# A change to a kernel

A Trainium2 kernel in Tile. Each change is traced through the code before it is run; then its result is given, and at the end why.

## The inputs

From the reference program:

~~~python
D_MODEL = 2048
BATCH = 1
SEQ = 256
DEPTH = 1
MEM_LEN = 256
ATT_HEADS = 8
HEAD_DIM = 128
ATT_WIDTH = ATT_HEADS * HEAD_DIM
IDX_HEADS = 16
IDX_DIM = 64
TOPK_MAX = 256
Q_BLOCK = 128
POOL_WINDOWS = (2, 4, 8, 16)
N_POOL = len(POOL_WINDOWS)
POOL_GROUP = 128
POOL_WIDTH = N_POOL * POOL_GROUP
MEM_HEADS = 4
MEM_WIDTH = MEM_HEADS * HEAD_DIM
N_BRANCH = 3
D_FF = 5632
ALPHA = (2 * DEPTH) ** 0.25
BETA = (8 * DEPTH) ** -0.25
LN_EPS = 1e-5
SPLIT_SIZES = (ATT_WIDTH, ATT_WIDTH, ATT_WIDTH, IDX_HEADS * IDX_DIM, IDX_DIM, IDX_HEADS, POOL_WIDTH, MEM_WIDTH, N_BRANCH * D_MODEL)
SPLIT_IDX = tuple(int(v) for v in np.cumsum(SPLIT_SIZES)[:-1])
D_IN = int(sum(SPLIT_SIZES))
kernel_name = "hybrid_dsa_pool_mem_macaron_deepnorm"
f32 = jnp.float32
_drawn_inputs = setup_inputs
def setup_inputs(seed: int = 0) -> dict:
    key = jax.random.key(seed)
    ks = jax.random.split(key, 21)
    L, D = DEPTH, D_MODEL
    def n(k, shape, scale):
        return jax.random.normal(k, shape, jnp.float32) * scale
    return {
        "x": n(ks[0], (BATCH, SEQ, D), 1.0),
        "mem": n(ks[1], (BATCH, MEM_LEN, D), 1.0),
        "w_ffn1_up": n(ks[2], (L, D, 2 * D_FF), D ** -0.5),
        "w_ffn1_down": n(ks[3], (L, D_FF, D), BETA * D_FF ** -0.5),
        "ln1_g": 1.0 + n(ks[4], (L, D), 0.02),
        "ln1_b": n(ks[5], (L, D), 0.02),
        "w_in": n(ks[6], (L, D, D_IN), D ** -0.5),
        "b_gate": n(ks[7], (L, N_BRANCH * D), 0.1),
        "w_mem_kv": n(ks[8], (L, D, 2 * MEM_WIDTH), D ** -0.5),
        "w_pool": n(ks[9], (L, N_POOL, POOL_GROUP, POOL_GROUP), POOL_GROUP ** -0.5),
        "pool_scale": 1.0 + n(ks[10], (L, POOL_WIDTH), 0.02),
        "w_br_att": n(ks[11], (L, ATT_WIDTH, D), ATT_WIDTH ** -0.5),
        "w_br_pool": n(ks[12], (L, POOL_WIDTH, D), POOL_WIDTH ** -0.5),
        "w_br_mem": n(ks[13], (L, MEM_WIDTH, D), MEM_WIDTH ** -0.5),
        "w_out": n(ks[14], (L, D, D), BETA * D ** -0.5),
        "ln2_g": 1.0 + n(ks[15], (L, D), 0.02),
        "ln2_b": n(ks[16], (L, D), 0.02),
        "w_ffn2_up": n(ks[17], (L, D, 2 * D_FF), D ** -0.5),
        "w_ffn2_down": n(ks[18], (L, D_FF, D), BETA * D_FF ** -0.5),
        "ln3_g": 1.0 + n(ks[19], (L, D), 0.02),
        "ln3_b": n(ks[20], (L, D), 0.02),
    }
def setup_inputs(seed=0):
    import zlib
    import numpy as np
    out = dict(_drawn_inputs(seed))
    spreads = {}
    factors = {'b_gate': 5.65,
     'pool_scale': 166.624,
     'ln2_g': 2.717,
     'ln2_b': 2.872,
     'ln3_g': 24.785,
     'ln3_b': 24.433,
     'mem': 4.005,
     'ln1_b': 3.775,
     'w_mem_kv': 3.942,
     'w_br_mem': 3.864,
     'w_br_att': 6.968}
    for name, (base, spread) in spreads.items():
        noise = np.random.default_rng([zlib.crc32(name.encode()), seed]).standard_normal(out[name].shape)
        drawn = base * np.exp(spread * noise) if base else spread * noise
        out[name] = __import__('jax').numpy.asarray(drawn.astype(out[name].dtype))
    for name, factor in factors.items():
        out[name] = (out[name] * factor).astype(out[name].dtype)
    return out
~~~

## The kernel

This version passes the check below. Parts that the changes do not touch are left out, as marked.

~~~python
from contextlib import ExitStack, nullcontext
import numpy as np
import concourse.bass as bass
import concourse.tile as tile
from concourse import mybir
from concourse._compat import with_exitstack
F32 = mybir.dt.float32
F32R = mybir.dt.float32r
AF = mybir.ActivationFunctionType
ALU = mybir.AluOpType
AX = mybir.AxisListType
PSUM = bass.MemoryType.PSUM
DRAM = bass.MemoryType.DRAM
P = 128
SEQ = 256
D_MODEL = 2048
D_FF = 5632
KD = D_MODEL // P
KF = D_FF // P
NFF = D_FF // 512
ND = D_MODEL // 512
ATT_HEADS = 8
IDX_HEADS = 16
MEM_HEADS = 4
TOPK = 64
WINDOWS = (2, 4, 8, 16)
ALPHA = 2.0 ** 0.25
EPS = 1e-5
SCALE = P ** -0.5
BIG = 1e38
TAKEN = -3e38
W_CHUNKS = dict(q=(0, 1), k=(2, 3), v=(4, 5), qi=(6, 7), u=(8,), qm=(9,))
GL0 = 10
PAGES = dict(pg=22, gt=6)
TMPS = 8
HIDDEN = ((0, 4), (4, 8), (8, NFF))
class Layer:
    def __init__(self, ctx, tc):
        self.tc, self.nc = tc, tc.nc
        pool = lambda name, **kw: ctx.enter_context(tc.tile_pool(name=name, bufs=1, **kw))
        self.sb = pool("sb")
        self.ps = pool("ps", space=PSUM)
        self.dram = pool("dram", space=DRAM)
        self.n = 0
        self.waiting = []
    def after_mark(self):
        return self.tc.issue_after(self.mark.ins)
    def later(self, stages):
        self.waiting.append(stages)
    def tick(self):
        while self.waiting:
            if next(self.waiting[0], self) is not self:
                return True
            self.waiting.pop(0)
        return False
    def drain(self):
        while self.tick():
            pass
    def tile(self, tag, shape, dt=F32, bufs=1):
        self.n += 1
        return self.sb.tile(shape, dt, name=f"{tag}_{self.n}", tag=tag, bufs=bufs)
    def page(self, dt=F32, tag="pg"):
        return self.tile(tag, [P, 1024], dt, PAGES[tag])
    def pages(self, n, dt=F32R, tags=()):
        return [self.page(dt, tags[i] if i < len(tags) else "pg") for i in range(n)]
    def tmp(self, shape=(P, 512), dt=F32):
        return self.tile("tmp", list(shape), dt, TMPS)
    def acc(self):
        self.n += 1
        return self.ps.tile([P, 512], F32, name=f"acc_{self.n}", tag="ps", bufs=8)
    def tr(self):
        self.n += 1
        return self.ps.tile([P, 512], F32, name=f"tr_{self.n}", tag="ps", bufs=8)
    def split(self, h, l, src):
        self.nc.scalar.copy(h, src)
        self.nc.vector.tensor_sub(l, src, h.bitcast(F32))
    def split_scaled(self, h, l, src, scale):
        self.nc.scalar.activation(h, src, AF.Copy, scale=scale)
        self.nc.vector.scalar_tensor_tensor(l, src, scale, h.bitcast(F32), op0=ALU.mult, op1=ALU.subtract)
    def raw(self, shape=(P, 2, 512)):
        return self.tile("raw", list(shape), F32, 9)
    def load_half(self, src, i):
        raw = self.raw()
        self.nc.sync.dma_start(raw, src[:, 2 * i:2 * i + 2, :])
        return raw
    def halves(self, raw, paged=False):
        if paged:
            h, l = (self.page(F32R).rearrange("p (k n) -> p k n", k=2) for _ in range(2))
        else:
            h = self.tile("wh", [P, 2, 512], F32R, 4)
            l = self.tile("wl", [P, 2, 512], F32R, 4)
        self.split(h, l, raw)
        return h, l
    def load_w(self, src, paged=False, cut=None):
        out = []
        for i in range(2):
            if cut is None:
                out.append(self.halves(self.load_half(src, i), paged))
                continue
            raw = self.raw()
            h = self.tile("wh", [P, 2, 512], F32R, 4)
            l = self.tile("wl", [P, 2, 512], F32R, 4)
            for k in range(2):
                cut(2 * i + k)
                self.nc.sync.dma_start(raw[:, k, :], src[:, 2 * i + k, :])
                self.split(h[:, k, :], l[:, k, :], raw[:, k, :])
            out.append((h, l))
        return out
    def behind(self, ins):
        return nullcontext() if ins is None else self.tc.issue_after(ins.ins)
    def gemm(self, act, w, groups, head=0, tail=0, before=None, cut=None):
        nc = self.nc
        accs = [self.acc(), self.acc()]
        kts = 4 * groups
        def step(tt, kt, wh, wl):
            ah, al = act(kt, tt)
            for i, (a, b) in enumerate(((ah, wh), (ah, wl), (al, wh))):
                self.product = nc.tensor.matmul(accs[tt], lhsT=a, rhs=b, start=kt == 0 and i == 0,
                                                stop=kt == kts - 1 and i == 2)
        held = []
        for g in range(groups):
            if before is not None:
                before(g)
            with self.behind(self.scaled if head and g >= head - 2 else None):
                ws = self.load_w(w[g], paged=g < head - 2 or groups - tail <= g < groups - 2,
                                 cut=cut if g == 0 else None)
            parts = [(4 * g + kk, ws[kk // 2][0][:, kk % 2, :], ws[kk // 2][1][:, kk % 2, :]) for kk in range(4)]
            held += parts
            if g < head - 1 or groups > g + 1 > groups - tail:
                continue
            if g == head - 1 or g >= groups - tail:
                order = [(tt, part) for tt in range(2) for part in held]
            else:
                order = [(tt, part) for part in held for tt in range(2)]
            for tt, part in order:
                step(tt, *part)
            held = []
            self.tick()
        return accs
    def forms(self, hp, lp):
        nc = self.nc
        a = self.page()
        nc.vector.tensor_add(a, hp.bitcast(F32), lp.bitcast(F32))
        q = a.rearrange("p (j k i t) -> p i j k t", j=2, k=2, i=2)
        f = self.page()
        fv = f.rearrange("p (f k t) -> p f k t", f=4, k=2)
        nc.vector.tensor_sub(fv[:, 0], q[:, 1, 0], q[:, 1, 1])
        nc.vector.tensor_sub(fv[:, 1], fv[:, 0], q[:, 0, 0])
        nc.vector.tensor_sub(fv[:, 2], q[:, 0, 0], q[:, 1, 0])
        nc.vector.tensor_add(fv[:, 3], q[:, 0, 1], fv[:, 1])
        h, l = self.page(F32R), self.page(F32R)
        self.split(h, l, f)
        return h, l
    def pair(self, act, forms, w0, w1, groups, take):
        nc = self.nc
        banks, left = {}, {}
        others = range(1, groups)
        def add(bank, lhs, w, close=None):
            fresh = bank not in banks
            if fresh:
                banks[bank] = self.acc()
                left[bank] = {"00": 1, "01": 1, "10": 4, "11": 1}[bank] + 2 * len(others)
            left[bank] -= 1
            for k in range(2):
                ah, al = lhs(k)
                for i, (a, b) in enumerate(((ah, w[0]), (ah, w[1]), (al, w[0]))):
                    nc.tensor.matmul(banks[bank], lhsT=a, rhs=b[:, k, :], start=fresh and k == 0 and i == 0,
                                     stop=(close is not None or left[bank] == 0) and k == 1 and i == 2,
                                     skip_group_check=bank in ("10", "11"))
            if close is not None:
                take(close, banks[bank])
            if left[bank] == 0:
                take(bank, banks[bank])
        def quarter(g, i, j):
            return lambda k: act(4 * g + 2 * j + k, i)
        def form(i):
            return lambda k: tuple(v[:, (2 * i + k) * P:(2 * i + k + 1) * P] for v in forms)
        def whole(g, col, j):
            w = self.halves(self.load_half((w0, w1)[col][g], j))
            for i in range(2):
                add(f"{i}{col}", quarter(g, i, j), w)
        fill = [(g, 1, j) for j in range(2) for g in others]
        def filler():
            if fill:
                whole(*fill.pop(0))
        b00 = self.load_half(w0[0], 0)
        b01 = self.load_half(w1[0], 0)
        s = self.halves(b00)
        nc.vector.tensor_add(b00, b00, b01)
        add("10", quarter(0, 0, 0), s, "1")
        b10 = self.load_half(w0[0], 1)
        s = self.halves(b10)
        add("00", quarter(0, 0, 1), s)
        self.tick()
        b11 = self.load_half(w1[0], 1)
        s = self.halves(b00)
        nc.vector.tensor_add(b00, b00, b11)
        add("11", form(0), s, "5")
        filler()
        self.tick()
        s = self.halves(b00)
        nc.vector.tensor_add(b00, b00, b10)
        add("10", form(1), s, "16")
        nc.vector.tensor_add(b01, b01, b11)
        filler()
        s = self.halves(b01)
        add("10", form(2), s, "167")
        filler()
        self.tick()
        s = self.halves(b11)
        add("01", form(3), s)
        filler()
        s = self.halves(b00)
        add("10", quarter(0, 1, 1), s)
        while fill:
            filler()
        self.tick()
        for g in others:
            for j in range(2):
                whole(g, 0, j)
    def act_pages(self, hp, lp):
        def act(kt, tt):
            s = slice((kt % 4) * 256 + tt * P, (kt % 4) * 256 + tt * P + P)
            return hp[kt // 4][:, s], lp[kt // 4][:, s]
        return act
    def transpose4(self, src):
        t = self.tr()
        for i in range(4):
            self.nc.tensor.transpose(t[:, i * P:(i + 1) * P], src[:, i * P:(i + 1) * P], self.ident)
        return t
    @staticmethod
    def part(page, tt):
        return page.rearrange("p (k t) -> p k t", k=4)[:, :, tt * P:(tt + 1) * P]
    def to_feature(self, src, hpage, lpage, tt, scale=None):
        t = self.transpose4(src).rearrange("p (k t) -> p k t", k=4)
        h, l = self.part(hpage, tt), self.part(lpage, tt)
        if scale is None:
            self.split(h, l, t)
        else:
            self.split_scaled(h, l, t, scale)
    def load_split_T(self, src, hp, lp, i, c=slice(0, 1024), paged=False, queue=None):
        raw = self.page() if paged else self.raw((P, 1024))
        (queue or self.nc.scalar).dma_start(raw[:, c], src[:, 4 * i:4 * i + 4, :].rearrange("p k t -> p (k t)")[:, c])
        self.split(hp[i][:, c], lp[i][:, c], raw[:, c])
    def ffn(self, xh, xl, w_up, w_down, resid, g, b, finish, before_last=None, before=None, cut=None,
            filler=None):
        nc = self.nc
        act = self.act_pages(xh, xl)
        norm = Norm(self, resid, g, b)
        forms = None
        def place(ts, ph, pl):
            for tt in range(2):
                self.to_feature(ts[tt], ph, pl, tt)
                yield
        def up(j):
            s = {}
            def take(name, bank):
                if name in ("1", "5", "16", "167"):
                    s[name] = self.tmp()
                    nc.scalar.copy(s[name], bank)
                if name == "16":
                    nc.vector.tensor_sub(s["16"], s["5"], s["16"])
                elif name == "01":
                    nc.vector.tensor_add(s["16"], bank, s["16"])
                elif name == "11":
                    nc.vector.tensor_sub(s["167"], bank, s["167"])
                elif name == "00":
                    nc.vector.tensor_add(s["1"], bank, s["1"])
                elif name == "10":
                    s["10"] = bank
            self.pair(act, forms, w_up[j], w_up[NFF + j], 4, take)
            return (s["1"], s["10"]), (s["16"], s["167"])
        for lo, hi in HIDDEN:
            hh, hl = [], []
            for j in range(lo, hi):
                if j == 0:
                    a = self.gemm(act, w_up[0], 4, head=4 if before is None else 0, before=before, cut=cut)
                    u = self.gemm(act, w_up[NFF], 4)
                    forms = self.forms(xh[0], xl[0])
                else:
                    a, u = up(j)
                ph, pl = self.page(F32R), self.page(F32R)
                ts = [self.tmp(), self.tmp()]
                for tt, t in enumerate(ts):
                    nc.scalar.activation(t, a[tt], AF.Tanh, scale=0.5)
                    nc.vector.scalar_tensor_tensor(t, t, 1.0, a[tt], op0=ALU.add, op1=ALU.mult)
                    nc.vector.scalar_tensor_tensor(t, t, 0.25, u[tt], op0=ALU.mult, op1=ALU.mult)
                self.later(place(ts, ph, pl))
                hh.append(ph)
                hl.append(pl)
            last = hi == NFF
            if lo == 0:
                norm.load()
            if last:
                norm.load_scales()
            w = [w_down[n][lo:hi] for n in range(ND)]
            norm.add(self.act_pages(hh, hl), w, hi - lo, lo == 0, last, before_last,
                     3 if before_last is None else 2, self.forms(hh[0], hl[0]))
        norm.finish(finish, filler)
    def project_norm(self, act, w, groups, resid, g, b, finish):
        norm = Norm(self, resid, g, b)
        norm.load()
        norm.load_scales()
        norm.add(act, w, groups, True, True, None, 4)
        norm.finish(finish)
    def norm_to_feature(self, dram):
        def finish():
            hp = self.pages(ND)
            lp = self.pages(ND)
            self.out_pages = (hp, lp)
            def sink(tt, n, zz):
                self.to_feature(zz, hp[n], lp[n], tt)
                self.nc.gpsimd.dma_start(dram[tt * P:(tt + 1) * P, 512 * n:512 * n + 512], zz)
            return sink
        return finish
    def softmax(self, s, src, m):
        nc = self.nc
        st = self.tile("sm", [P, 4], F32, 4)
        nc.vector.tensor_reduce(st[:, 0:1], src, axis=AX.X, op=ALU.max, negate=True)
        nc.scalar.activation(s, src, AF.Exp, bias=st[:, 0:1], accum_out=st[:, 1:2])
        nc.vector.reciprocal(st[:, 2:3], st[:, 1:2])
        nc.vector.tensor_scalar(s, s, st[:, 2:3], None, op0=ALU.mult)
    def mm3(self, out, ah, al, bh, bl, start=True, stop=True):
        for i, (a, b) in enumerate(((ah, bh), (ah, bl), (al, bh))):
            self.nc.tensor.matmul(out, lhsT=a, rhs=b, start=start and i == 0, stop=stop and i == 2)
    def attend_heads(self, heads, qh, ql, kh, kl, vh, vl, oh, ol, base, causal, bias=None):
        nc = self.nc
        o = [None]
        def probabilities(i):
            out = []
            for tt in range(2):
# ... lines 332 to 336 left out
                s = self.tile("s1", [P, 256], F32, 4)
# ... lines 338 to 347 left out
        def turn(probs):
# ... lines 349 to 353 left out
            ph = self.tile("pt", [P, 2, 256], F32R, 2)
            pl = self.tile("pt", [P, 2, 256], F32R, 2)
# ... lines 356 to 360 left out
            return ph, pl
        def weigh(i, ph, pl):
            if i % 2 == 0:
                o[0] = self.tr()
            oo = o[0][:, (i % 2) * 256:(i % 2) * 256 + 256]
            for st in range(2):
                t0 = P if causal and st else 0
                vs = slice(st * 512 + i * P, st * 512 + i * P + P)
                self.mm3(oo[:, t0:], vh[:, vs], vl[:, vs], ph[:, st, t0:], pl[:, st, t0:],
                         start=st == 0, stop=st == 1)
            if i % 2:
                c = slice((i - 1) * 256, (i + 1) * 256)
                self.split(oh[:, c], ol[:, c], o[0])
        probs, turned = {}, {}
        for i in range(heads + 2):
            if i >= 2:
                weigh(i - 2, *turned.pop(i - 2))
            if 1 <= i <= heads:
                turned[i - 1] = turn(probs.pop(i - 1))
            if i < heads:
                probs[i] = probabilities(i)
            yield
class Norm:
    def __init__(self, layer, resid, g, b):
        self.layer, self.nc = layer, layer.nc
        self.resid, self.g, self.b = resid, g, b
    def load(self):
        L = self.layer
        self.z = [L.page(tag="gt") for _ in range(ND)]
        for n in range(ND):
            for tt in range(2):
                L.mark = self.nc.gpsimd.dma_start(self.z[n][:, 512 * tt:512 * tt + 512],
                                                  self.resid[tt * P:(tt + 1) * P, 512 * n:512 * n + 512])
    def load_scales(self):
        L = self.layer
        self.gb = [L.page(tag="gt" if i < 2 else "pg") for i in range(ND)]
        with L.after_mark():
            for n in range(ND):
                for i, v in enumerate((self.g, self.b)):
                    L.mark = self.nc.gpsimd.dma_start(
                        self.gb[n][:, 512 * i:512 * i + 512],
                        bass.AP(tensor=v.tensor, offset=v.offset + 512 * n, ap=[[0, P], [1, 512]]))
    def add(self, act, w, groups, first, last, before_last, tail, forms=None):
        L, nc = self.layer, self.nc
        if last:
            self.stats = [L.tile("stats", [P, ND, 6], F32, 2) for _ in range(2)]
        fresh = first
        def z(n, tt):
            return self.z[n][:, 512 * tt:512 * tt + 512]
        def whole(n):
            end = last and n == ND - 1
            accs = L.gemm(act, w[n], groups, tail=tail if end else 0, before=before_last if end else None)
            for tt in range(2):
                if fresh:
                    nc.vector.scalar_tensor_tensor(z(n, tt), z(n, tt), ALPHA, accs[tt], op0=ALU.mult, op1=ALU.add)
                else:
                    nc.vector.tensor_add(z(n, tt), z(n, tt), accs[tt])
                if last:
                    nc.vector.bn_stats(self.stats[tt][:, n, :], z(n, tt))
        def take(n):
            begun = set() if fresh else {"00", "01", "10", "11"}
            def on(name, bank):
                to = {"1": "00", "5": "01", "16": "01", "167": "11"}.get(name, name)
                zz = z(n + int(to[1]), int(to[0]))
                if to not in begun:
                    nc.vector.scalar_tensor_tensor(zz, zz, ALPHA, bank, op0=ALU.mult,
                                                   op1=ALU.subtract if name == "167" else ALU.add)
                    begun.add(to)
                else:
                    (nc.vector.tensor_sub if name in ("16", "167") else nc.vector.tensor_add)(zz, zz, bank)
                if last and name == to:
                    nc.vector.bn_stats(self.stats[int(to[0])][:, n + int(to[1]), :], zz)
            return on
        for n in range(0, ND, 2):
            if forms is None or last and n == ND - 2:
                whole(n)
                whole(n + 1)
            else:
                L.pair(act, forms, w[n], w[n + 1], groups, take(n))
    def finish(self, finish, filler=None):
        L, nc = self.layer, self.nc
        last_product = L.product if filler is None else None
        if filler is not None:
            filler()
        sink = finish()
        for tt in range(2):
            with L.tc.high_priority() if filler is None else nullcontext():
                mv = L.tile("mv", [P, 8], F32, 2)
                nc.vector.bn_aggr(mv[:, 0:2], self.stats[tt])
                nc.vector.tensor_scalar(mv[:, 2:3], mv[:, 1:2], EPS, None, op0=ALU.add)
                nc.gpsimd.tensor_tensor(mv[:, 3:4], mv[:, 2:3], L.mhalf, op=ALU.pow)
                nc.vector.scalar_tensor_tensor(mv[:, 4:5], mv[:, 3:4], mv[:, 3:4], mv[:, 2:3],
                                               op0=ALU.mult, op1=ALU.mult)
                nc.vector.tensor_scalar(mv[:, 5:6], mv[:, 4:5], -0.5, 1.5, op0=ALU.mult, op1=ALU.add)
                L.scaled = nc.vector.tensor_mul(mv[:, 6:7], mv[:, 3:4], mv[:, 5:6])
                for n in range(ND):
                    zz = self.z[n][:, 512 * tt:512 * tt + 512]
                    nc.vector.scalar_tensor_tensor(zz, zz, mv[:, 0:1], self.gb[n][:, :512],
                                                   op0=ALU.subtract, op1=ALU.mult)
                    nc.vector.scalar_tensor_tensor(zz, zz, mv[:, 6:7], self.gb[n][:, 512:],
                                                   op0=ALU.mult, op1=ALU.add)
                    with L.behind(last_product if tt == 0 else None):
                        sink(tt, n, zz)
@with_exitstack
def layer_kernel(ctx: ExitStack, tc: tile.TileContext, x, xT, memT, up1, down1, w_in, w_kw, b_gate, w_kv, w_pool,
                 pool_scale, br_att, br_pool, br_mem, w_out, up2, down2, ln, consts, band_c, out):
    nc = tc.nc
    L = Layer(ctx, tc)
    L.ident = L.tile("ident", [P, P])
    nc.gpsimd.dma_start(L.ident, consts[:, 2048:2176])
    L.mhalf = L.tile("mhalf", [P, 1])
    nc.gpsimd.memset(L.mhalf, -0.5)
    pscale = L.tile("pscale", [P, 4])
    nc.gpsimd.dma_start(pscale, pool_scale)
    h1_d = L.dram.tile([SEQ, D_MODEL], F32, name="h1_d")
    h2_d = L.dram.tile([SEQ, D_MODEL], F32, name="h2_d")
    xh = L.pages(ND)
    xl = L.pages(ND)
    x0 = L.page()
    idle = L.tile("s1", [P, 512], mybir.dt.bfloat16, 4)
    nc.vector.memset(idle, 0.0)
    nothing = L.tr()
    for i in range(10):
        nc.tensor.matmul(nothing, lhsT=idle[:, :P], rhs=idle, start=i == 0, stop=i == 9)
    mem = ([], [])
    def load_mem(g):
        for _ in range(2 if g < 2 else 0):
            for p in mem:
                p.append(L.page(F32R))
            L.load_split_T(memT, *mem, len(mem[0]) - 1)
    def feature_chunk(accs, scale=None):
        ph, pl = L.page(F32R), L.page(F32R)
        ts = [L.tmp(), L.tmp()]
        for tt, t in enumerate(ts):
            if scale is None:
                nc.scalar.copy(t, accs[tt])
            else:
                nc.scalar.activation(t, accs[tt], AF.Copy, scale=scale)
        def place():
            for tt in range(2):
                L.to_feature(ts[tt], ph, pl, tt)
            yield
        L.later(place())
        return ph, pl
    def token_chunk(accs):
        ph, pl = L.page(F32R), L.page(F32R)
        for tt in range(2):
            c = slice(512 * tt, 512 * tt + 512)
            L.split(ph[:, c], pl[:, c], accs[tt])
        return ph, pl
    mem_kv = []
    def mem_gemm(i):
        return (feature_chunk, token_chunk)[i](L.gemm(L.act_pages(*mem), w_kv[i], 4))
    def load_x(g):
        if g:
            L.load_split_T(xT, xh, xl, g, paged=True, queue=nc.sync)
    def load_x0(k):
        c = slice(256 * k, 256 * k + 256)
        nc.sync.dma_start(x0[:, c], xT[:, k, :])
        L.split(xh[0][:, c], xl[0][:, c], x0[:, c])
    L.ffn(xh, xl, up1, down1, x, ln[0], ln[1], L.norm_to_feature(h1_d), load_mem, load_x, load_x0,
          lambda: mem_kv.append(mem_gemm(0)))
    hh, hl = L.out_pages
    act = L.act_pages(hh, hl)
    mem_kv.append(mem_gemm(1))
    km, vm = mem_kv
    def proj(name, i=0):
        return L.gemm(act, w_in[W_CHUNKS[name][i]], 4)
    dc = L.page()
    with L.after_mark():
        nc.gpsimd.dma_start(dc, consts[:, :1024])
    dist = dc[:, :512].rearrange("p (a s) -> p a s", a=2)
    cm = dc[:, 512:].rearrange("p (a s) -> p a s", a=2)
    kwh, kwl = L.pages(2), L.pages(2)
    for i in range(2):
        raw = L.raw((P, 1024))
        nc.sync.dma_start(raw, w_kw[:, i, :])
        L.split(kwh[i], kwl[i], raw)
    ki = L.page(F32R)
    nc.vector.memset(ki.bitcast(F32), 0.0)
    kw_ps = L.tr()
    for kt in range(KD):
        c = slice((kt % 8) * P, (kt % 8) * P + P)
        t = slice((kt % 4) * 256, (kt % 4) * 256 + 256)
        L.mm3(kw_ps[:, :256], kwh[kt // 8][:, c], kwl[kt // 8][:, c], hh[kt // 4][:, t], hl[kt // 4][:, t],
              start=kt == 0, stop=kt == KD - 1)
    kw = L.tile("s1", [P, 256], F32, 4)
    nc.scalar.copy(kw, kw_ps[:, :256])
    kwsh, kwsl = L.tile("s1", [P, 256], F32R, 4), L.tile("s1", [P, 256], F32R, 4)
    L.split(kwsh[:64, :], kwsl[:64, :], kw_ps[:64, :256])
    both = L.tile("both", [64, P], F32R)
    for i in range(2):
        nc.vector.tensor_copy(both[:, 64 * i:64 * i + 64], L.ident[:64, :64])
    kb_ps = L.tr()
    for i, v in enumerate((kwsh, kwsl)):
        nc.tensor.matmul(kb_ps[:, 256 * i:256 * i + 256], lhsT=both, rhs=v[:64, :], start=True, stop=True)
    for i in range(2):
        r, c = slice(64 * i, 64 * i + 64), slice(256 * i, 256 * i + 256)
        nc.scalar.copy(ki[r, c], kb_ps[r, :256])
        nc.vector.tensor_copy(ki[r, 512 + 256 * i:768 + 256 * i], kb_ps[r, 256:])
    kih, kil = (ki[:, 512 * i:512 * i + 512].rearrange("p (a s) -> p a s", a=2) for i in range(2))
    wts = L.tile("wts", [P, 2, IDX_HEADS])
    wt_ps = L.tr()
    for tt in range(2):
# ... lines 565 to 597 left out
        raw = L.raw((P, 1024))
# ... lines 599 to 601 left out
    raw = L.tmp()
# ... lines 603 to 606 left out
    ph, pl = L.page(F32R), L.page(F32R)
    def pooling():
        halves = {}
        for g in range(5):
# ... lines 611 to 615 left out
            if g < 4:
# ... lines 617 to 622 left out
                pooled = L.tile("s1", [P, 256], F32, 4)
                nc.vector.tensor_mul(pooled, ps[:, :256], rc[:, g * 256:g * 256 + 256])
                halves[g] = L.tile("s1", [P, 256], F32R, 4), L.tile("s1", [P, 256], F32R, 4)
# ... lines 626 to 632 left out
    def gate(c):
        for br in range(3):
            n = br * ND + c
            accs = L.gemm(act, w_in[GL0 + n], 4)
            bg = L.tmp()
            nc.gpsimd.dma_start(bg, bass.AP(tensor=b_gate.tensor, offset=b_gate.offset + 512 * n, ap=[[0, P], [1, 512]]))
            gt = gates[br, c] = L.page(tag="gt")
            for tt in range(2):
                s = gt[:, 512 * tt:512 * tt + 512]
                nc.vector.tensor_add(s, accs[tt], bg)
                nc.scalar.activation(s, s, AF.Tanh, scale=0.5)
    ah, al = L.pages(2), L.pages(2)
    def choose():
        for tt in range(2):
            m = P * (tt + 1)
            work = score[:, tt, :m]
            nc.vector.tensor_tensor(work, work, cm[:, tt, :m], op=ALU.min)
            for r in range(TOPK // 8):
                m8 = L.tile("m8", [P, 8], F32, 2)
                nc.vector.max(m8, work)
                nc.vector.match_replace(work, m8, work, TAKEN)
            nc.vector.tensor_scalar(work, work, -2e38, 2 * BIG, op0=ALU.is_le, op1=ALU.mult)
            nc.vector.scalar_tensor_tensor(msel[:, tt, :m], work, -BIG, cm[:, tt, :m], op0=ALU.add, op1=ALU.min)
    def attend(hf):
        q = feature_chunk(proj("q", hf), SCALE)
        k = feature_chunk(proj("k", hf))
        v = token_chunk(proj("v", hf))
        L.drain()
        if hf == 0:
            choose()
        L.later(L.attend_heads(4, *q, *k, *v, ah[hf], al[hf], 4 * hf, True, (dist, msel)))
# ... lines 664 to 668 left out
    yh, yl = [], []
    def branch(c):
        acts = ((L.act_pages(ah, al), br_att, 2), (L.act_pages([ph], [pl]), br_pool, 1),
                (L.act_pages([mh], [ml]), br_mem, 1))
        for br, (a, w, groups) in enumerate(acts):
            accs = L.gemm(a, w[c], groups)
            gt = gates[br, c]
            for tt in range(2):
                s = gt[:, 512 * tt:512 * tt + 512]
                nc.vector.scalar_tensor_tensor(s, s, 1.0, accs[tt], op0=ALU.add, op1=ALU.mult)
        yh.append(L.page(F32R))
        yl.append(L.page(F32R))
        for tt in range(2):
            g = [gates[br, c][:, 512 * tt:512 * tt + 512] for br in range(3)]
            nc.vector.tensor_add(g[0], g[0], g[1])
            nc.vector.tensor_add(g[0], g[0], g[2])
        def place():
            for tt in range(2):
                L.to_feature(gates[0, c][:, 512 * tt:512 * tt + 512], yh[c], yl[c], tt, 0.5)
            yield
        L.later(place())
    branch(0)
    gate(2)
    branch(1)
    gate(3)
    branch(2)
    branch(3)
    L.project_norm(L.act_pages(yh, yl), w_out, 4, h1_d, ln[2], ln[3], L.norm_to_feature(h2_d))
    def finish():
        def sink(tt, n, zz):
            nc.sync.dma_start(out[tt * P:(tt + 1) * P, 512 * n:512 * n + 512], zz)
        return sink
    L.ffn(*L.out_pages, up2, down2, h2_d, ln[4], ln[5], finish)
def _w(a):
    k, n = a.shape
    return np.ascontiguousarray(a.reshape(k // 512, 4, P, n // 512, 512).transpose(3, 0, 2, 1, 4))
def _t(a):
    return np.ascontiguousarray(a.T.reshape(-1, P, a.shape[0]).transpose(1, 0, 2))
def _constants():
    f = np.float32
    pos = np.arange(SEQ)
    dist = pos[None, :] - pos[:, None]
    tiles = lambda a: a.reshape(2, P, SEQ).transpose(1, 0, 2).reshape(P, 2 * SEQ)
    cnt = np.minimum(pos[None, :] + 1, np.array(WINDOWS)[:, None])
    rc = np.broadcast_to((f(1.0) / cnt.astype(f)).reshape(1, -1), (P, 4 * SEQ))
# ... lines 714 to 719 left out
def kernel(x, mem, w_ffn1_up, w_ffn1_down, ln1_g, ln1_b, w_in, b_gate, w_mem_kv, w_pool, pool_scale, w_br_att,
# ... lines 721 to 725 left out
    rows = lambda a: np.ascontiguousarray(a.reshape(KD, P, -1).transpose(1, 0, 2))
    arrays = dict(
        x=np.ascontiguousarray(np.asarray(x)[0]),
        xT=_t(np.asarray(x)[0]),
        memT=_t(np.asarray(mem)[0]),
# ... lines 731 to 741 left out
        w_out=_w(np.asarray(w_out)[0]),
        up2=_w(np.asarray(w_ffn2_up)[0]),
        down2=_w(np.asarray(w_ffn2_down)[0]),
# ... lines 745 to 749 left out
    aps = {n: nc.dram_tensor(f"in_{n}", a.shape, mybir.dt.from_np(a.dtype), kind="ExternalInput").ap()
           for n, a in arrays.items()}
    out = nc.dram_tensor("out_0", (SEQ, D_MODEL), F32, kind="ExternalOutput").ap()
# ... lines 753 to 759 left out
~~~

## The check

Each version is built for the chip and then run in the instruction-level simulator with its race detector on. The run must end, and the outputs must be finite and agree with the reference within bounds. A version can fail by a data race, a semaphore race, a deadlock, NaN or inf, wrong values, a read of memory that it has not written, or a refusal by the build. The simulator fills memory that was never written with NaN and refuses most reads of bytes that still belong to an earlier tile. Tile gives a tile its slot at its first write; tiles of one tag take their slots in the order in which the code first writes them, while other ready work may be reordered; a deadlock over slots is found when the kernel is built. The race detector takes semaphore waits and drains, with what follows from them, as order. Queue order serves between TensorE's matmuls and transposes, except in the row-tile case below; on another engine it does not order a compute instruction's write after an earlier compute instruction's read, whatever the distance. It also counts as data races, when nothing orders them, two engines on one PSUM bank and 32-partition quadrant, reads included; two matmuls from different row tiles of one tiling mode into one bank and quadrant; and two Pool instructions in which different Q7 cores both read or both write the same 16 partitions, the cores being counted from each operand's start partition. A wait on an engine's compute instruction covers its earlier compute instructions. Most reads of SBUF or PSUM bytes last written under another tensor's name are refused, padding included.

## Change 1, to the kernel above

~~~diff
--- before.py
+++ after.py
@@ -43,8 +43,14 @@
         self.dram = pool("dram", space=DRAM)
         self.n = 0
         self.waiting = []
+        self.back = []
+        self.mark = None
     def after_mark(self):
-        return self.tc.issue_after(self.mark.ins)
+        return self.behind(self.mark)
+    def behind(self, ins):
+        return nullcontext() if ins is None else self.tc.issue_after(ins.ins)
+    def hold(self, page):
+        self.mark = self.nc.gpsimd.tensor_copy(self.tile("held", [P, 1], F32, 2), page.bitcast(F32)[:, :1])
     def later(self, stages):
         self.waiting.append(stages)
     def tick(self):
@@ -106,24 +112,22 @@
                 self.split(h[:, k, :], l[:, k, :], raw[:, k, :])
             out.append((h, l))
         return out
-    def behind(self, ins):
-        return nullcontext() if ins is None else self.tc.issue_after(ins.ins)
-    def gemm(self, act, w, groups, head=0, tail=0, before=None, cut=None):
+    def gemm(self, act, w, groups, head=0, tail=0, before=None, cut=None, between=None):
         nc = self.nc
         accs = [self.acc(), self.acc()]
         kts = 4 * groups
+        self.products = []
         def step(tt, kt, wh, wl):
             ah, al = act(kt, tt)
             for i, (a, b) in enumerate(((ah, wh), (ah, wl), (al, wh))):
-                self.product = nc.tensor.matmul(accs[tt], lhsT=a, rhs=b, start=kt == 0 and i == 0,
-                                                stop=kt == kts - 1 and i == 2)
+                self.products.append(nc.tensor.matmul(accs[tt], lhsT=a, rhs=b, start=kt == 0 and i == 0,
+                                                      stop=kt == kts - 1 and i == 2))
         held = []
         for g in range(groups):
             if before is not None:
                 before(g)
-            with self.behind(self.scaled if head and g >= head - 2 else None):
-                ws = self.load_w(w[g], paged=g < head - 2 or groups - tail <= g < groups - 2,
-                                 cut=cut if g == 0 else None)
+            ws = self.load_w(w[g], paged=g < head - 2 or groups - tail <= g < groups - 2,
+                             cut=cut if g == 0 else None)
             parts = [(4 * g + kk, ws[kk // 2][0][:, kk % 2, :], ws[kk // 2][1][:, kk % 2, :]) for kk in range(4)]
             held += parts
             if g < head - 1 or groups > g + 1 > groups - tail:
@@ -132,7 +136,9 @@
                 order = [(tt, part) for tt in range(2) for part in held]
             else:
                 order = [(tt, part) for part in held for tt in range(2)]
-            for tt, part in order:
+            for i, (tt, part) in enumerate(order):
+                if between is not None and g == head - 1 and i == len(held):
+                    between()
                 step(tt, *part)
             held = []
             self.tick()
@@ -151,7 +157,7 @@
         h, l = self.page(F32R), self.page(F32R)
         self.split(h, l, f)
         return h, l
-    def pair(self, act, forms, w0, w1, groups, take):
+    def pair(self, act, forms, w0, w1, groups, take, done):
         nc = self.nc
         banks, left = {}, {}
         others = range(1, groups)
@@ -179,45 +185,54 @@
             w = self.halves(self.load_half((w0, w1)[col][g], j))
             for i in range(2):
                 add(f"{i}{col}", quarter(g, i, j), w)
-        fill = [(g, 1, j) for j in range(2) for g in others]
-        def filler():
-            if fill:
-                whole(*fill.pop(0))
-        b00 = self.load_half(w0[0], 0)
-        b01 = self.load_half(w1[0], 0)
-        s = self.halves(b00)
-        nc.vector.tensor_add(b00, b00, b01)
-        add("10", quarter(0, 0, 0), s, "1")
-        b10 = self.load_half(w0[0], 1)
-        s = self.halves(b10)
-        add("00", quarter(0, 0, 1), s)
-        self.tick()
-        b11 = self.load_half(w1[0], 1)
-        s = self.halves(b00)
-        nc.vector.tensor_add(b00, b00, b11)
-        add("11", form(0), s, "5")
-        filler()
-        self.tick()
-        s = self.halves(b00)
-        nc.vector.tensor_add(b00, b00, b10)
-        add("10", form(1), s, "16")
-        nc.vector.tensor_add(b01, b01, b11)
-        filler()
-        s = self.halves(b01)
-        add("10", form(2), s, "167")
-        filler()
-        self.tick()
-        s = self.halves(b11)
-        add("01", form(3), s)
-        filler()
-        s = self.halves(b00)
-        add("10", quarter(0, 1, 1), s)
-        while fill:
-            filler()
-        self.tick()
-        for g in others:
-            for j in range(2):
-                whole(g, 0, j)
+        raw = {}
+        def one():
+            raw["00"] = self.load_half(w0[0], 0)
+            raw["01"] = self.load_half(w1[0], 0)
+            s = self.halves(raw["00"])
+            nc.vector.tensor_add(raw["00"], raw["00"], raw["01"])
+            add("10", quarter(0, 0, 0), s, "1")
+        def two():
+            raw["10"] = self.load_half(w0[0], 1)
+            s = self.halves(raw["10"])
+            add("00", quarter(0, 0, 1), s)
+        def five():
+            raw["11"] = self.load_half(w1[0], 1)
+            s = self.halves(raw["00"])
+            nc.vector.tensor_add(raw["00"], raw["00"], raw["11"])
+            add("11", form(0), s, "5")
+        def six():
+            s = self.halves(raw["00"])
+            nc.vector.tensor_add(raw["00"], raw["00"], raw["10"])
+            nc.vector.tensor_add(raw["01"], raw["01"], raw["11"])
+            add("10", form(1), s, "16")
+        def seven():
+            s = self.halves(raw["01"])
+            add("10", form(2), s, "167")
+        def three():
+            s = self.halves(raw["11"])
+            add("01", form(3), s)
+        def four():
+            s = self.halves(raw["00"])
+            add("10", quarter(0, 1, 1), s)
+        units = [[lambda g=g, j=j, col=col: whole(g, col, j) for g in others for j in range(2)] for col in range(2)]
+        return ([one, two, five, six, seven], [units[1][0], three, units[1][1], four] + units[1][2:],
+                units[0] + [done])
+    def stream(self, parts):
+        front, middle, back = parts
+        behind = self.back
+        for i in range(max(len(front), len(behind))):
+            for step in behind[i:i + 1] + front[i:i + 1]:
+                step()
+        self.back = back
+        for i, step in enumerate(middle):
+            step()
+            if i > 2:
+                self.tick()
+    def flush(self):
+        for step in self.back:
+            step()
+        self.back = []
     def act_pages(self, hp, lp):
         def act(kt, tt):
             s = slice((kt % 4) * 256 + tt * P, (kt % 4) * 256 + tt * P + P)
@@ -238,12 +253,12 @@
             self.split(h, l, t)
         else:
             self.split_scaled(h, l, t, scale)
-    def load_split_T(self, src, hp, lp, i, c=slice(0, 1024), paged=False, queue=None):
-        raw = self.page() if paged else self.raw((P, 1024))
-        (queue or self.nc.scalar).dma_start(raw[:, c], src[:, 4 * i:4 * i + 4, :].rearrange("p k t -> p (k t)")[:, c])
-        self.split(hp[i][:, c], lp[i][:, c], raw[:, c])
+    def load_split_T(self, src, hp, lp, i, queue, page=None):
+        raw = self.raw((P, 1024)) if page is None else page
+        queue.dma_start(raw, src[:, 4 * i:4 * i + 4, :].rearrange("p k t -> p (k t)"))
+        self.split(hp[i], lp[i], raw)
     def ffn(self, xh, xl, w_up, w_down, resid, g, b, finish, before_last=None, before=None, cut=None,
-            filler=None):
+            filler=None, between=None):
         nc = self.nc
         act = self.act_pages(xh, xl)
         norm = Norm(self, resid, g, b)
@@ -252,7 +267,7 @@
             for tt in range(2):
                 self.to_feature(ts[tt], ph, pl, tt)
                 yield
-        def up(j):
+        def up(j, hh, hl):
             s = {}
             def take(name, bank):
                 if name in ("1", "5", "16", "167"):
@@ -268,30 +283,36 @@
                     nc.vector.tensor_add(s["1"], bank, s["1"])
                 elif name == "10":
                     s["10"] = bank
-            self.pair(act, forms, w_up[j], w_up[NFF + j], 4, take)
-            return (s["1"], s["10"]), (s["16"], s["167"])
+            def done():
+                gated((s["1"], s["10"]), (s["16"], s["167"]), hh, hl)
+            return self.pair(act, forms, w_up[j], w_up[NFF + j], 4, take, done)
+        def gated(a, u, hh, hl):
+            ph, pl = self.page(F32R), self.page(F32R)
+            ts = [self.tmp(), self.tmp()]
+            for tt, t in enumerate(ts):
+                nc.scalar.activation(t, a[tt], AF.Tanh, scale=0.5)
+                nc.vector.scalar_tensor_tensor(t, t, 1.0, a[tt], op0=ALU.add, op1=ALU.mult)
+                nc.vector.scalar_tensor_tensor(t, t, 0.25, u[tt], op0=ALU.mult, op1=ALU.mult)
+            self.later(place(ts, ph, pl))
+            hh.append(ph)
+            hl.append(pl)
         for lo, hi in HIDDEN:
             hh, hl = [], []
             for j in range(lo, hi):
                 if j == 0:
-                    a = self.gemm(act, w_up[0], 4, head=4 if before is None else 0, before=before, cut=cut)
+                    a = self.gemm(act, w_up[0], 4, head=4 if before is None else 0, before=before, cut=cut,
+                                  between=between)
                     u = self.gemm(act, w_up[NFF], 4)
                     forms = self.forms(xh[0], xl[0])
+                    gated(a, u, hh, hl)
                 else:
-                    a, u = up(j)
-                ph, pl = self.page(F32R), self.page(F32R)
-                ts = [self.tmp(), self.tmp()]
-                for tt, t in enumerate(ts):
-                    nc.scalar.activation(t, a[tt], AF.Tanh, scale=0.5)
-                    nc.vector.scalar_tensor_tensor(t, t, 1.0, a[tt], op0=ALU.add, op1=ALU.mult)
-                    nc.vector.scalar_tensor_tensor(t, t, 0.25, u[tt], op0=ALU.mult, op1=ALU.mult)
-                self.later(place(ts, ph, pl))
-                hh.append(ph)
-                hl.append(pl)
+                    self.stream(up(j, hh, hl))
             last = hi == NFF
             if lo == 0:
+                self.hold(hh[1])
                 norm.load()
             if last:
+                self.hold(hh[0])
                 norm.load_scales()
             w = [w_down[n][lo:hi] for n in range(ND)]
             norm.add(self.act_pages(hh, hl), w, hi - lo, lo == 0, last, before_last,
@@ -302,7 +323,7 @@
         norm.load()
         norm.load_scales()
         norm.add(act, w, groups, True, True, None, 4)
-        norm.finish(finish)
+        return norm.finish(finish, defer=True)
     def norm_to_feature(self, dram):
         def finish():
             hp = self.pages(ND)
@@ -387,10 +408,11 @@
     def load(self):
         L = self.layer
         self.z = [L.page(tag="gt") for _ in range(ND)]
-        for n in range(ND):
-            for tt in range(2):
-                L.mark = self.nc.gpsimd.dma_start(self.z[n][:, 512 * tt:512 * tt + 512],
-                                                  self.resid[tt * P:(tt + 1) * P, 512 * n:512 * n + 512])
+        with L.after_mark():
+            for n in range(ND):
+                for tt in range(2):
+                    L.mark = self.nc.gpsimd.dma_start(self.z[n][:, 512 * tt:512 * tt + 512],
+                                                      self.resid[tt * P:(tt + 1) * P, 512 * n:512 * n + 512])
     def load_scales(self):
         L = self.layer
         self.gb = [L.page(tag="gt" if i < 2 else "pg") for i in range(ND)]
@@ -433,16 +455,27 @@
             return on
         for n in range(0, ND, 2):
             if forms is None or last and n == ND - 2:
+                L.flush()
                 whole(n)
                 whole(n + 1)
             else:
-                L.pair(act, forms, w[n], w[n + 1], groups, take(n))
-    def finish(self, finish, filler=None):
+                L.stream(L.pair(act, forms, w[n], w[n + 1], groups, take(n), lambda: None))
+    def finish(self, finish, filler=None, defer=False):
         L, nc = self.layer, self.nc
-        last_product = L.product if filler is None else None
+        mark = L.products[-12] if defer else None
         if filler is not None:
             filler()
         sink = finish()
+        def rows(tt, mv, ins):
+            with L.tc.high_priority() if filler is None else nullcontext():
+                for n in range(ND):
+                    zz = self.z[n][:, 512 * tt:512 * tt + 512]
+                    nc.vector.scalar_tensor_tensor(zz, zz, mv[:, 0:1], self.gb[n][:, :512],
+                                                   op0=ALU.subtract, op1=ALU.mult)
+                    nc.vector.scalar_tensor_tensor(zz, zz, mv[:, 6:7], self.gb[n][:, 512:],
+                                                   op0=ALU.mult, op1=ALU.add)
+                    with L.behind(ins):
+                        sink(tt, n, zz)
         for tt in range(2):
             with L.tc.high_priority() if filler is None else nullcontext():
                 mv = L.tile("mv", [P, 8], F32, 2)
@@ -452,15 +485,10 @@
                 nc.vector.scalar_tensor_tensor(mv[:, 4:5], mv[:, 3:4], mv[:, 3:4], mv[:, 2:3],
                                                op0=ALU.mult, op1=ALU.mult)
                 nc.vector.tensor_scalar(mv[:, 5:6], mv[:, 4:5], -0.5, 1.5, op0=ALU.mult, op1=ALU.add)
-                L.scaled = nc.vector.tensor_mul(mv[:, 6:7], mv[:, 3:4], mv[:, 5:6])
-                for n in range(ND):
-                    zz = self.z[n][:, 512 * tt:512 * tt + 512]
-                    nc.vector.scalar_tensor_tensor(zz, zz, mv[:, 0:1], self.gb[n][:, :512],
-                                                   op0=ALU.subtract, op1=ALU.mult)
-                    nc.vector.scalar_tensor_tensor(zz, zz, mv[:, 6:7], self.gb[n][:, 512:],
-                                                   op0=ALU.mult, op1=ALU.add)
-                    with L.behind(last_product if tt == 0 else None):
-                        sink(tt, n, zz)
+                nc.vector.tensor_mul(mv[:, 6:7], mv[:, 3:4], mv[:, 5:6])
+            if tt and defer:
+                return lambda: rows(1, mv, L.products[-1])
+            rows(tt, mv, mark)
 @with_exitstack
 def layer_kernel(ctx: ExitStack, tc: tile.TileContext, x, xT, memT, up1, down1, w_in, w_kw, b_gate, w_kv, w_pool,
                  pool_scale, br_att, br_pool, br_mem, w_out, up2, down2, ln, consts, band_c, out):
@@ -476,7 +504,7 @@
     h2_d = L.dram.tile([SEQ, D_MODEL], F32, name="h2_d")
     xh = L.pages(ND)
     xl = L.pages(ND)
-    x0 = L.page()
+    x0 = L.page(tag="gt")
     idle = L.tile("s1", [P, 512], mybir.dt.bfloat16, 4)
     nc.vector.memset(idle, 0.0)
     nothing = L.tr()
@@ -487,7 +515,7 @@
         for _ in range(2 if g < 2 else 0):
             for p in mem:
                 p.append(L.page(F32R))
-            L.load_split_T(memT, *mem, len(mem[0]) - 1)
+            L.load_split_T(memT, *mem, len(mem[0]) - 1, nc.scalar)
     def feature_chunk(accs, scale=None):
         ph, pl = L.page(F32R), L.page(F32R)
         ts = [L.tmp(), L.tmp()]
@@ -513,7 +541,7 @@
         return (feature_chunk, token_chunk)[i](L.gemm(L.act_pages(*mem), w_kv[i], 4))
     def load_x(g):
         if g:
-            L.load_split_T(xT, xh, xl, g, paged=True, queue=nc.sync)
+            L.load_split_T(xT, xh, xl, g, nc.sync, L.page(tag="gt"))
     def load_x0(k):
         c = slice(256 * k, 256 * k + 256)
         nc.sync.dma_start(x0[:, c], xT[:, k, :])
@@ -537,7 +565,7 @@
         nc.sync.dma_start(raw, w_kw[:, i, :])
         L.split(kwh[i], kwl[i], raw)
     ki = L.page(F32R)
-    nc.vector.memset(ki.bitcast(F32), 0.0)
+    L.zeroed = nc.vector.memset(ki.bitcast(F32), 0.0)
     kw_ps = L.tr()
     for kt in range(KD):
         c = slice((kt % 8) * P, (kt % 8) * P + P)
@@ -550,7 +578,8 @@
     L.split(kwsh[:64, :], kwsl[:64, :], kw_ps[:64, :256])
     both = L.tile("both", [64, P], F32R)
     for i in range(2):
-        nc.vector.tensor_copy(both[:, 64 * i:64 * i + 64], L.ident[:64, :64])
+        with L.behind(L.zeroed):
+            nc.vector.tensor_copy(both[:, 64 * i:64 * i + 64], L.ident[:64, :64])
     kb_ps = L.tr()
     for i, v in enumerate((kwsh, kwsl)):
         nc.tensor.matmul(kb_ps[:, 256 * i:256 * i + 256], lhsT=both, rhs=v[:64, :], start=True, stop=True)
@@ -693,12 +722,12 @@
     gate(3)
     branch(2)
     branch(3)
-    L.project_norm(L.act_pages(yh, yl), w_out, 4, h1_d, ln[2], ln[3], L.norm_to_feature(h2_d))
+    rest = L.project_norm(L.act_pages(yh, yl), w_out, 4, h1_d, ln[2], ln[3], L.norm_to_feature(h2_d))
     def finish():
         def sink(tt, n, zz):
             nc.sync.dma_start(out[tt * P:(tt + 1) * P, 512 * n:512 * n + 512], zz)
         return sink
-    L.ffn(*L.out_pages, up2, down2, h2_d, ln[4], ln[5], finish)
+    L.ffn(*L.out_pages, up2, down2, h2_d, ln[4], ln[5], finish, between=rest)
 def _w(a):
     k, n = a.shape
     return np.ascontiguousarray(a.reshape(k // 512, 4, P, n // 512, 512).transpose(3, 0, 2, 1, 4))
~~~

### Trace

1. The diff, in order.
- `Layer.__init__`: adds `back`, `mark`. `after_mark` goes through `behind`. `hold` adds a GpSimd copy into tag `held` ([P,1], 2 slots).
- `gemm`: keeps `self.products`, drops the `self.scaled` edge, calls `between` before the second token half when `g == head - 1`.
- `pair`: returns three lists of steps (front, middle, back) instead of running them. `stream` runs the previous back with the new front, then the middle, with `tick` for `i > 2`. `flush` runs what remains.
- `load_split_T`: queue and page are passed in. `x0` and the x loads move from tag `pg` to `gt`.
- `ffn`: `up` becomes a stream and `gated` runs as the `done` step. `hold` comes before `load` and `load_scales`.
- `Norm`: `load` goes behind the mark; `add` streams or flushes; `finish` may defer the rows of tt=1.
- `layer_kernel`: `L.zeroed` orders the copies into `both`; `between=rest` goes to the second `ffn`.

2. `hold`. Is the byte it reads written? `hold(hh[1])` comes after j=0..3. `done` of j=1 runs in `stream(up(2))`, and the middle of that stream has 8 steps, with ticks at i=3..7. `place` needs two ticks, so page 1 is whole. `hold(hh[0])` in the last chunk reads j=8, which was gated and placed in `stream(up(9))`. Column 0 lies in the tt=0 part. The operands are SBUF, F32 views, legal for GpSimd. Closed by the ticks of the streams named.

3. SBUF space. The visible tags are pg 90112, gt 24576, tmp 16384, raw 36864, wh 16384, wl 16384, s1 4096, pt 4096, ident 512, both 512, and under 1 KiB of small ones, about 210500 bytes. The Trainium skill's SBUF page leaves about 208 KiB (212992 bytes). `held` adds two small padded slots, 64 bytes at 32 each. Some lines are left out, so the full total is not certain from the print; the growth is small.

4. Page slots. `x0` and three x pages take 4 of 6 `gt` slots. The four `z` pages come next and need 8 in all, but the x pages are released after their splits, which depend on nothing in `z`. For `pg` at the first down phase: x 8, forms 2, `hh`/`hl` for j=0..2 6, down forms with two temporaries 4, making 20. The pages of j=3 are then 2 more, 22 at most. Closed by `PAGES = dict(pg=22, gt=6)`.

5. `tmp` slots across a stream. The old pair keeps "1", "16", "167" until `done` (its "5" dies at the subtraction). The new front creates "1", "5", "16", "167", with "5" dead after six. At `done`, old 3 + new 3 + `ts` 2 = 8 slots. The `ts` of the page before was placed in the previous middle. This fits `TMPS = 8`.

6. PSUM banks. "01" (1+6 adds) and "11" (1+6 adds) close in the middle for four groups; "00" and "10" stay for the back. The next front opens "10", "00", "11", so 5 of 8 banks are held, leaving 3 for transposes and "01". The snapshots "1", "16", "167" still follow one, six, seven on the pair's own bank "10", and `banks` is a dict per pair. The counts 4 + 2·len(others) and 1 + 2·len(others) are met. Closed.

7. `between`. `rest` holds the second `mv` tile, and `mv` has 2 slots with no later user before it runs. In the second `ffn`, `head=4`, so at g=3 `len(held)` is 16. The 48 products of tt=0 are issued, then `rows(1, mv, L.products[-1])` writes the tt=1 parts, and only then do the tt=1 products read them. `hp` and `lp` get their slots in `rows(0, ...)`. The edge points to an earlier TensorE product. Closed by `between()` standing ahead of `step(tt, *part)`.

8. `L.zeroed`: both instructions are on VectorE and the memset is earlier in the code, so the edge closes no cycle with the dependencies that follow code order.

9. When is an `hh` page complete with respect to the down pair that reads it? `done` of the chunk's last j runs in the first down stream, at loop index 6 of the back (six units, then `done`). It appends the page and queues `place`. `place` runs `self.to_feature(ts[tt], ph, pl, tt)` then `yield`, so one tick writes one token half and two ticks write the page.

10. Chunks of four groups. The middle is i=0 (g1,j0), 1 three, 2 (g1,j1), 3 four, 4 (g2,j0), 5 (g2,j1), 6 (g3,j0), 7 (g3,j1). The pending page is `hh[3]`. Ticks follow i=3 (tt=0) and i=4 (tt=1). The first read of `hh[3]` is at i=6. `hh[2]` was placed in `stream(up(3))` in the first such chunk and in `stream(up(7))` in the second. These chunks are in order.

11. The last chunk, `HIDDEN[2] = (8, 11)`, has 3 groups: `groups = hi - lo = 3`, `others = range(1, 3)`. `units[1]` is (g1,j0), (g1,j1), (g2,j0), (g2,j1). The middle from `[units[1][0], three, units[1][1], four] + units[1][2:]` is i=0 (g1,j0), 1 three, 2 (g1,j1), 3 four, 4 (g2,j0), 5 (g2,j1). The pending page is now `hh[2]` (j=10), read from i=4.

12. Ticks before i=4: `if i > 2: self.tick()` fires after i=3 only. Does that tick do both halves? `tick` returns True as soon as `next(...)` gives a yielded None, which is not `self`. The queue holds only `place` of j=10, since j=9 was finished by the ticks in the middle of `stream(up(10))`. So exactly tt=0 is written.

13. Is there another place that ticks? `hold`, `load_scales` and `self.forms` do not, and the front/back loop of `stream` does not. The `last and n == ND - 2` branch concerns n=2 only, so n=0 streams.

14. The read at i=4: `whole(2, 1, 0)` loops `for i in range(2)` and calls `quarter(2, i, 0)`, that is `act(8 + k, i)`. For i=1, k=0 the slice is 128:256 of `hh[2]` and `hl[2]`. `to_feature(..., tt=1)` writes those columns and is traced only at the tick after i=4. The page got its slot from the tt=0 write, so these columns hold nothing written under this tile's name; the slot's bytes are an earlier page's. Tile tracks dependencies in code order, so it makes the later write wait for this read rather than precede it. The former code ticked after two and again after the first filler, before any g=2 step.

15. Forecast. Steps 2 to 8 bring no fault from the printed lines. Step 14 is certain on every schedule and occurs in the first `ffn`. The matmuls of (g2,j0) with tt=1 read columns 128:256 before their tile has written them. The simulator should refuse the read ahead of any NaN or wrong value reaching an output.

Verdict before the run: it reads memory that it has not written, or goes out of bounds (chance of passing: 4 in 100).

### Result

The version read memory that it had not written, or went out of bounds.

~~~text
RuntimeError: Attempt to read data for sbuf tensor pg_1027_5178 (id: 948) accessed memory that's potentially conflicting with
  - pg_696_3517 (line 67, id: 643)
~~~

## Trying a fix

Step 14 found this fault. The message's `pg_1027_5178` is a `pg` tile read where the bytes still belong to the earlier tile `pg_696_3517`. A repair must place both halves of `hh[2]` before middle step i=4; one earlier tick in `stream` supplies that for every chunk.

~~~diff
--- before.py
+++ after.py
@@ -228,5 +228,5 @@
         for i, step in enumerate(middle):
             step()
-            if i > 2:
+            if i > 1:
                 self.tick()
     def flush(self):
~~~

The ticks after i=2 and i=3 now write tt=0 and tt=1 before (g2,j0) reads them, in both `ffn` calls. Chunks of four groups read the pending page only at i=6. By i=2 all four banks of the pair are open and no page or `tmp` tile is first written between the old and new tick places, so the slot orders stay. The main risk is a fault in the deferred rows or a left-out line that this refusal hid. Chance of passing: 87 in 100.

The patched version passed the check.

The pass confirms that both halves of `hh[2]` must be placed before i=4, and it showed no further fault in the deferred rows or left-out lines; the patched version was not run on a chip. The patch cures the fault and keeps the streams. A `stream` with a page waiting to be placed now places its first half one middle step sooner, so one step less stands between `gated` and the first transposes. The printed code shows no other place to mend.

## Why change 1 failed

A read that is traced before the write it needs cannot wait for that write; Tile makes the later write wait for the read instead. The check supplies the other rule: most reads of SBUF or PSUM bytes last written under another tensor's name are refused.

Before the change, `place` was queued before the down pair began, and `pair` ticked twice ahead of any g=2 step.

A chip would be harmed as well (not run): nothing makes the matmul wait for the late write, so it multiplies the older page's data.

The trace in hindsight. The forecast of the trace was right, and steps 11, 12 and 14 decided it. Step 10 shows why chunks of four groups are spared.

Step 3 could not be certain of the full total because of left-out lines. The patched version passed with only the tick test changed, so the doubts of steps 2 to 8 about slots, banks, the deferred rows and the added edges are settled for this check.

To carry over. When work that fills a buffer in stages is moved into a later software-pipelined stream, count the stages finished before the first read for the shortest trip count as well as the usual one.
